# A change to a kernel

A Trainium2 kernel in raw Bass. Each change is traced through the code before it is run; then its result is given, and at the end why.

## The inputs

From the reference program:

~~~python
D_MODEL = 1024
BATCH = 1
SEQ = 512
DEPTH = 1
DEC_BATCH = 8
DEC_SEQ = 4
PAST_LEN = 1024
PAGE_SIZE = 128
NSA_HEADS = 16
NSA_GROUPS = 4
NSA_HPG = NSA_HEADS // NSA_GROUPS
NSA_DK = D_MODEL // NSA_HEADS
CMP_BLOCK = 32
CMP_STRIDE = 16
CMP_HID = 4 * NSA_DK
SEL_BLOCK = 64
N_SEL = 16
WINDOW = 512
FORCE_BONUS = 1e4
N_KV_SLOTS = 4
DIFF_HEADS = 8
DIFF_DD = D_MODEL // (2 * DIFF_HEADS)
DIFF_DV = 2 * DIFF_DD
D_FF = 4 * D_MODEL
NUM_BUCKETS = 32
MAX_DISTANCE = 128
Q_BLOCK = 128
EPS = 1e-6
NEG_INF = -1e30
TINY = 1e-30
SPLIT_SIZES = (NSA_HEADS * NSA_DK, 6 * NSA_GROUPS * NSA_DK, 3 * NSA_HEADS,
               2 * DIFF_HEADS * DIFF_DD, 2 * DIFF_HEADS * DIFF_DD, DIFF_HEADS * DIFF_DV,
               D_MODEL, D_MODEL)
SPLIT_POINTS = tuple(int(v) for v in np.cumsum(SPLIT_SIZES)[:-1])
N_IN = int(sum(SPLIT_SIZES))
kernel_name = "nsa_diffattn_gated_hybrid_step"
~~~

The reference program's inputs, by name, type and shape:

~~~text
x_prompt: float32 [1, 512, 1024]
x_sample: float32 [8, 4, 1024]
cache_nsa_kv: float32 [1, 80, 128, 4, 4, 64]
cache_diff_kv: float32 [1, 80, 128, 2, 8, 128]
cache_nsa_win: float32 [1, 8, 512, 2, 4, 64]
page_table: int32 [8, 8]
rel_bias_table: float32 [32, 24]
attn_norm: float32 [1, 1024]
w_in: float32 [1, 1024, 7728]
nsa_q_gain: float32 [1, 64]
nsa_k_gain: float32 [1, 64]
cmp_pe_k: float32 [1, 32, 64]
cmp_w1_k: float32 [1, 2048, 256]
cmp_w2_k: float32 [1, 256, 64]
cmp_pe_v: float32 [1, 32, 64]
cmp_w1_v: float32 [1, 2048, 256]
cmp_w2_v: float32 [1, 256, 64]
diff_q_gain: float32 [1, 64]
diff_k_gain: float32 [1, 64]
lambda_q1: float32 [1, 64]
lambda_k1: float32 [1, 64]
lambda_q2: float32 [1, 64]
lambda_k2: float32 [1, 64]
diff_subln: float32 [1, 128]
w_o: float32 [1, 1024, 1024]
mlp_norm: float32 [1, 1024]
w_up: float32 [1, 1024, 4096]
w_down: float32 [1, 4096, 1024]
~~~

## The kernel

This version passes the check below. Parts that the changes do not touch are left out, as marked.

~~~python
import math
from contextlib import ExitStack
import numpy as np
import concourse.bass as bass
from concourse import mybir
from concourse.alu_op_type import AluOpType as ALU
F32 = mybir.dt.float32
F32R = mybir.dt.float32r
I32 = mybir.dt.int32
ACT = mybir.ActivationFunctionType
AX = mybir.AxisListType
P = 128
# ... lines 13 to 20 left out
HEADS, GROUPS, DK = 16, 4, 64
HPG = HEADS // GROUPS
KVW = GROUPS * DK
CMP_BLOCK, CMP_STRIDE, CMP_HID = 32, 16, 256
# ... lines 25 to 35 left out
KT = D_MODEL // P
# ... lines 37 to 44 left out
    def __init__(self, eng, sem, base=0):
        self.eng, self.sem, self.base, self.n = eng, sem, base, 0
# ... lines 47 to 51 left out
class Space:
# ... lines 53 to 57 left out
    def sb(self, name, shape, dt=F32):
        return self.ctx.enter_context(self.nc.sbuf_tensor(f"{self.stage}_{name}", shape, dt))
    def top(self):
        return (SBUF_BYTES - self.nc.sbuf_bytes_remaining) // 32 * 32
    def over(self, name, shape, at, dt=F32R):
        return self.nc.alloc_sbuf_tensor_at(f"{self.stage}_{name}", shape, dt, offset=at)
# ... lines 64 to 67 left out
    def sem(self, name):
        self.sems.append(self.nc.alloc_semaphore(f"{self.stage}_{name}"))
        return self.sems[-1]
# ... lines 71 to 73 left out
class Shared:
    def __init__(self, nc, ctx):
# ... lines 76 to 79 left out
        self.late = s.sb("late", [P, D_MODEL])
# ... lines 81 to 85 left out
        self.w1_in = [s.sem(f"w1_in{k}") for k in range(2)]
        self.w1_hi, self.w1_lo, self.pages_in = s.sem("w1_hi"), s.sem("w1_lo"), s.sem("pages_in")
# ... lines 88 to 114 left out
class Ahead:
    def __init__(self, s, ctx):
        self.win = s.ctx_sb(ctx, "win", [P, 2, WINDOW // P, 2 * KVW])
# ... lines 118 to 120 left out
        self.kc = s.ctx_sb(ctx, "kc", [P, KVW])
# ... lines 122 to 126 left out
        self.lam = s.ctx_sb(ctx, "lam", [P, 4])
class FirstQuarter:
    def __init__(self, s, shared):
        P2 = 2 * GROUPS * P
        at = SBUF_BYTES - 512 - 4 * (3 * P2 + 4 * P2 // 2)
        self.s = s
        self.laid = s.over("laid2", [P, 2, GROUPS, P], at, F32)
        self.xh = s.over("xh0", [P, 2, GROUPS * P], at + 4 * P2)
        self.xl = s.over("xl0", [P, 2, GROUPS * P], at + 8 * P2)
        self.xs = s.over("xs0", [P, 2, COLS], at + 12 * P2, F32)
        self.sh = s.over("sh0", [P, 2, COLS], at + 14 * P2)
        self.sl = s.over("sl0", [P, 2, COLS], at + 16 * P2)
        self.none = s.over("none", [P, CW], at + 18 * P2)
        self.pc = s.ps("pc", [P, 2, CW])
# ... lines 141 to 147 stand in the diff
        self.tile_done = s.sem("tile_done")
# ... lines 149 to 154 stand in the diff
            for x in range(4):
                kt = 4 * y + x
                ins = pe.matmul(self.pc[32 * x:32 * x + 1, k, 0:CMP_HID], shared.pe_t[:, k, kt:kt + 1], self.raw_w1[k][:, kt, :],
                                start=y == 0, stop=y == JP // 2 - 1)
        ins.then_inc(self.pe_mm, 1)
KEY_PAGES, KEYS_AHEAD = 4, 1
N_CONSTS = 14
def constant_loads(sp, d, g):
# ... lines 163 to 165 left out
    for b in range(2):
        rows = slice(ROWS * b, ROWS * (b + 1))
# ... lines 168 to 209 left out
    rows = d["cache_nsa"].rearrange("n t (h e) -> (n t h) e", h=2)
# ... lines 211 to 215 left out
def spread(ap, n):
    return bass.AP(tensor=ap.tensor, offset=ap.offset, ap=[[0, n]] + [list(x) for x in ap.ap][-1:])
Q_N, KV_N, G_N = 0, 1024, 2560
Q_D, K_D, V_D, GA, GB = 2608, 3632, 4656, 5680, 6704
CHUNKS = (
# ... lines 221 to 228 left out
NC = len(CHUNKS)
# ... lines 230 to 237 left out
def project(nc, d, shared, early, block):
    with ExitStack() as ctx:
# ... lines 240 to 250 left out
        w, wh, wl = (x[:].rearrange("p u (k c) -> p u k c", k=KT) for x in (shared.big, shared.hi, shared.lo))
        wg = s.sb("wg", [P, KT, 48])
        gates_t = s.sb("gates_t", [48, SEQ])
        stat = s.sb("stat", [P, 2, 3, 8])
        heads_gain = s.sb("heads_gain", [P, 4, DK])
        squares = s.sb("squares", [P, D_MODEL])
        wgh = s.sb("wgh", [P, KT, 48], F32R)
        wgl = s.sb("wgl", [P, KT, 48], F32R)
# ... lines 259 to 265 left out
        gains_in, table_in, heads_in = s.sem("gains_in"), s.sem("table_in"), s.sem("heads_in")
# ... lines 267 to 271 left out
        w_in = [s.sem(f"w_in{u}") for u in range(2)]
        wg_in = s.sem("wg_in")
        w_hi, w_split = s.sem("w_hi"), s.sem("w_split")
        first_in = [s.sem(f"first_in{two}") for two in range(KT // 2)]
        first_hi, first_split, gates_split = s.sem("first_hi"), s.sem("first_split"), s.sem("gates_split")
# ... lines 277 to 282 left out
        rows = lambda t: P if t < QT else N_DEC
# ... lines 284 to 306 left out
        for n, (c, t) in enumerate(units):
# ... lines 308 to 310 left out
        def _(sp):
            for t in range(QT):
                sp.dma_start(x[:, t, :], d["x_prompt"][t * P:(t + 1) * P, :]).then_inc(x_in[t], 16)
            w_view = d["w_in"].rearrange("(k p) n -> p k n", p=P)
            for two in range(KT // 2):
                k = slice(2 * two, 2 * two + 2)
                sp.dma_start(w[:, 0, k, :], w_view[:, k, CHUNKS[0][0]:CHUNKS[0][0] + CW]).then_inc(first_in[two], 16)
# ... lines 318 to 325 stand in the diff
            sp.dma_start(shared.first_rows[:], d["decode_constants"][:, C_ALL:C_ALL + 8]).then_inc(shared.ids_in, 16)
            sp.dma_start(shared.k_gain[:], spread(d["nsa_k_gain"], P)).then_inc(shared.small_in, 16)
            for k, name in enumerate("kv"):
# ... lines 329 to 334 left out
            for n, (c, t) in enumerate(units):
                if t == 0 and FIRST_PAGES + 8 <= c < FIRST_PAGES + 10:
                    name = "kv"[c - FIRST_PAGES - 8]
                    with nc.allow_non_contiguous_dma("the position embedding, by contraction row"):
# ... lines 339 to 343 left out
                if t == QT and NC - 2 <= c < NC:
# ... lines 345 to 347 left out
                    for a in range(4):
                        for h in range(2):
                            sp.dma_start(shared.big[32 * a:32 * a + 32, 1 - k, :].rearrange("p (q h n) -> p h q n", h=2, n=CMP_HID)
                                         [:, h, :, :], w1[a, h, :, :, :]).then_inc(shared.w1_in[k], 16)
                if t == QT and c + 2 < NC:
                    sp.wait_ge(tile_done, unit_at[c, QT] + 1)
                    if c == 0:
                        sp.wait_ge(first_split, KT // 2)
                    at = CHUNKS[c + 2][0]
                    sp.dma_start(w[:, c % 2, :, :], w_view[:, :, at:at + CW]).then_inc(w_in[c % 2], 16)
# ... lines 358 to 367 left out
            shared.tiles, shared.last_place = len(units), at_place[NC - 1]
        @block.scalar
        def _(act):
            act.dma_start(ident[:], d["ident"]).then_inc(shared.ident_in, 16)
            act.dma_start(tab[0:BUCKETS, :], d["rel_bias_table"]).then_inc(table_in, 16)
# ... lines 373 to 378 stand in the diff
                    act.wait_ge(x_sq, t)
                nc.scalar.activation(squares[:], x[:, t, :], ACT.Square, accum_out=ssum[:, t:t + 1]).then_inc(x_sq, 1)
            def high_parts(k):
                act.wait_ge(x_turned, k + 1)
                nc.scalar.activation(xh[:, k, :], turn_bank(k), ACT.Copy, scale=gain[:, k:k + 1]).then_inc(x_hi, 1)
# ... lines 384 to 387 left out
            for two in range(KT // 2):
                k = slice(2 * two, 2 * two + 2)
# ... lines 390 to 392 left out
                nc.scalar.activation(wh[:, 0, k, :], w[:, 0, k, :], ACT.Copy).then_inc(first_hi, 1)
# ... lines 394 to 397 left out
            def split(c):
                act.wait_ge(w_in[c % 2], 16 * (c // 2 + (1 if c % 2 else 0)))
# ... lines 400 to 408 stand in the diff
                kind = CHUNKS[c][1] if c < NC else "gate"
                cols = 48 if c == NC else (CW if t < QT else P)
                rws = rows(t) if c == NC else P
# ... lines 412 to 415 left out
                if (c, t) == (NC - 1, QT):
                    act.wait_ge(tile_done, n + 1)
                    act.wait_ge(shared.w1_in[0], 16 * 8)
                    nc.scalar.activation(shared.hi[:, 1, :], shared.big[:, 1, :], ACT.Copy).then_inc(shared.w1_hi, 1)
                if kind in ("query", "key", "key_value"):
                    a, b = (rws, cols) if kind != "key_value" else ((P, KVW) if t < QT else (64, P))
                    act.wait_ge(tile_done, n + 1)
# ... lines 423 to 432 stand in the diff
                        act.wait_ge(stored[n % 3], store_level[n - 3])
                    nc.scalar.activation(y[0:rws, n % 3, 0:cols], ps[0:rws, t, 0:cols],
                                         ACT.Sigmoid, scale=rstd[0:rws, t:t + 1]).then_inc(bank_free[t], 1)
                if (c, t) == (NC - 1, 1):
                    act.wait_ge(early.laid_out, 1)
                    act.wait_ge(gates_mm, 1)
                    nc.scalar.activation(early.xh[:], shared.laid[:, 0:2, :, :].rearrange("p h g c -> p h (g c)"), ACT.Copy
# ... lines 440 to 449 stand in the diff
        def _(pool):
            step = Chain(pool, ids_step)
# ... lines 452 to 470 left out
        def _(dve):
# ... lines 472 to 474 left out
            nc.vector.nop().then_inc(w_split, 1)
# ... lines 476 to 481 left out
            def low_parts(k):
                dve.wait_ge(x_hi, k + 1)
                nc.vector.scalar_tensor_tensor(out=xl[:, k, :], in0=turn_bank(k), scalar=gain[:, k:k + 1],
                                               in1=xh[:, k, :].bitcast(F32), op0=ALU.mult, op1=ALU.subtract).then_inc(x_ready, 1)
            for two in range(KT // 2):
# ... lines 487 to 489 left out
                dve.wait_ge(first_hi, two + 1)
                nc.vector.tensor_tensor(wl[:, 0, k, :], w[:, 0, k, :], wh[:, 0, k, :].bitcast(F32),
                                        ALU.subtract).then_inc(first_split, 1)
# ... lines 493 to 503 left out
            step(nc.vector.tensor_scalar(rsq[:], rsq[:], 1.0 / DK, None, ALU.mult))
            def split(c):
# ... lines 506 to 514 stand in the diff
            n_sq = 0
            for n, (c, t) in enumerate(units):
                kind = CHUNKS[c][1] if c < NC else "gate"
                cols = CW if t < QT else P
                k = n % 3
                if (c, t) == (NC, QT):
                    dve.wait_ge(gates_mm, 1)
                    nc.vector.tensor_copy(gates_t[:], pt[0][0:48, :]).then_inc(gates_laid, 1)
                if (c, t) == (NC - 1, QT):
                    dve.wait_ge(shared.w1_hi, 1)
                    nc.vector.tensor_tensor(shared.lo[:, 1, :], shared.big[:, 1, :], shared.hi[:, 1, :].bitcast(F32),
                                            ALU.subtract).then_inc(shared.w1_lo, 1)
# ... lines 527 to 530 left out
                if kind in ("query", "key", "key_value"):
# ... lines 532 to 551 left out
                                            ALU.mult).then_inc(bank_free[t], 1)
                    dve.wait_ge(bank_free[t], at_place[c] + 2)
                    nc.vector.scalar_tensor_tensor(out=yv, in0=yv, scalar=rstd[0:a, t:t + 1],
# ... lines 555 to 560 stand in the diff
                if t == tiles_of(c)[-1] and c + 2 < NC:
                    split(c + 2)
            dve.wait_ge(shared.pages_in, 16 * 16)
            raw = early.raw(shared)
            for q in range(2):
                nc.vector.transpose(turned_blocks(shared.laid[:, 2 * q:2 * q + 2, :, :]), raw[:, :, q, 0:KVW]
# ... lines 567 to 569 left out
            dve.wait_ge(early.laid_out, 1)
            even, odd = two_of(shared.laid[:, 0:2, :, :].rearrange("p h g c -> p (h g c)"))
# ... lines 572 to 577 stand in the diff
            dve.wait_ge(early.s_hi, 1)
            nc.vector.tensor_tensor(early.sl[:], early.xs[:], early.sh[:].bitcast(F32), ALU.subtract).then_inc(early.s_lo, 1)
            dve.wait_ge(early.pe_mm, 1)
            half_a, half_b = early.raw_w1[0][:, 0:JP, :], early.raw_w1[0][:, JP:, :]
            nc.vector.tensor_tensor(half_a, half_a, half_b, ALU.add).then_inc(early.w_sum, 1)
# ... lines 583 to 588 stand in the diff
            pe.wait_ge(mask_row, 1)
            for j in range(4):
# ... lines 591 to 612 left out
            def full(u, place, last=False):
                samples(u, place)
                for t in range(QT):
                    pe.wait_ge(bank_free[t], place + 1)
                    for k in range(KT):
                        ins = product(u, t, k)
                    ins.then_inc(tile_done, 1)
# ... lines 620 to 625 stand in the diff
                    pe.matmul(pt[0][0:48, :], wgh[:, k, :], xh[:, k, :], start=k == 0, stop=False)
                    pe.matmul(pt[0][0:48, :], wgh[:, k, :], xl[:, k, :], start=False, stop=False)
                    ins = pe.matmul(pt[0][0:48, :], wgl[:, k, :], xh[:, k, :], start=False, stop=k == KT - 1)
                ins.then_inc(gates_mm, 1)
            def gates_rows(place):
                pe.wait_ge(bank_free[QT], place + 1)
                for k in range(KT):
                    ins = pe.matmul(ps[0:N_DEC, QT, 0:48], xsam[:, k, :], wg[:, k, :], start=k == 0, stop=k == KT - 1)
# ... lines 634 to 643 left out
            for k in range(KT // 2):
                pe.wait_ge(x_ready, k + 1)
                pe.wait_ge(first_split, k // 2 + 1)
# ... lines 647 to 656 left out
            pe.wait_ge(first_split, KT // 2)
# ... lines 658 to 667 left out
            with pe.Fori(0, NC // 2 - 1) as i:
                for u in (1, 0):
                    c = 2 * i + 2 - u
                    pe.wait_ge(w_split, c + 1)
                    full(u, c)
            gates_products()
            for u in (1, 0):
# ... lines 675 to 677 left out
                pe.wait_ge(w_split, c + 1)
# ... lines 679 to 692 left out
JP = CMP_STRIDE // 2
# ... lines 694 to 702 left out
def compress(nc, d, shared, early, block):
    with ExitStack() as ctx:
# ... lines 705 to 714 left out
        w1h, w1l, raw_w1 = ([x[:, 1 - k, :].rearrange("p (k n) -> p k n", n=CMP_HID) for k in range(2)]
                            for x in (shared.hi, shared.lo, shared.big))
        first_w1, second_w1 = [x[:, 0:JP, :] for x in raw_w1], [x[:, JP:, :] for x in raw_w1]
# ... lines 718 to 726 stand in the diff
        first_part = s.sb("first_part", [P, 2, COLS])
        ident, gain = shared.ident, shared.k_gain
        sq = s.sb("sq", [P, KVW])
        stat = s.sb("stat", [P, 3, GROUPS])
# ... lines 731 to 737 stand in the diff
        turned, x_hi, x_lo = s.sem("turned"), early.x_hi, early.x_lo
        x_sum, s_hi, s_lo = early.x_sum, early.s_hi, early.s_lo
# ... lines 740 to 744 left out
        N_PAIRS = DEC_B // 2
        N_UNITS = 2 * N_PAIRS
        N_Q = QUARTERS * N_UNITS
        PAIR_Q = 2 * QUARTERS
        XP = JP * (P + 2)
# ... lines 750 to 757 left out
        def _(sp):
# ... lines 759 to 765 left out
            for j, name in enumerate(("lambda_q1", "lambda_k1", "lambda_q2", "lambda_k2")):
                sp.dma_start(shared.lv[:, j, :], spread(d[name], P)).then_inc(shared.lv_in, 16)
            sp.dma_start(shared.gain[:], spread(d["diff_subln"], P)).then_inc(shared.lv_in, 16)
# ... lines 769 to 773 left out
            for a in range(4):
                sp.dma_start(raw[32 * a:32 * a + CHP, :, 0, :], nsa_p_tokens[a, :, :, 0:2 * KVW]).then_inc(prompt_in, 16)
# ... lines 776 to 794 left out
        def _(act):
            def split():
                act.wait_ge(w1_in[1], 16 * 8)
                nc.scalar.activation(w1h[1], raw_w1[1], ACT.Copy).then_inc(w1_hi, 1)
            def split_sum(k):
                act.wait_ge(w_sum, k + 1)
                nc.scalar.activation(wsh[k], first_w1[k], ACT.Copy).then_inc(w_sum_hi, 1)
            def high_parts(w):
                act.wait_ge(laid_out, w + 1)
                if w >= RING:
                    act.wait_ge(quarter_read, w - RING + 1)
                nc.scalar.activation(xh[w % RING], laid_rows[w % RING], ACT.Copy).then_inc(x_hi, 1)
# ... lines 807 to 818 stand in the diff
                    act.wait_ge(joined, n)
                nc.scalar.activation(first_part[:], parts_of(n, 0), ACT.Copy).then_inc(part_out, 1)
# ... lines 821 to 826 left out
            def norm(n):
                r = rows_of(n)
                act.wait_ge(row_mm, n + 1)
                if n >= 2:
                    act.wait_ge(summed, n)
                nc.scalar.activation(sq[0:r, :], pc[0:r, 0, 0:KVW], ACT.Square).then_inc(squared, 1)
                act.wait_ge(summed, n + 2)
                nc.scalar.activation(stat[0:r, 1, :], stat[0:r, 0, :], ACT.Sqrt).then_inc(rooted, 1)
            for w in range(1, N_Q):
                n, q = divmod(w - 7, QUARTERS)
                if n >= 0 and q == 0:
                    if n == 0:
                        act.wait_ge(pe_ready, 1)
                    gelu(n)
                n, q = divmod(w - 6, QUARTERS)
                if n >= 0 and q == 0:
                    if n == 0:
                        for k in range(3):
                            act.wait_ge(shared.rows_stored[k], shared.rows_level[k])
                    part(n)
# ... lines 847 to 865 stand in the diff
                nc.scalar.activation(hid_p[:, k, :], ph[:, k, 0:CMP_HID], ACT.Gelu_apprx_tanh).then_inc(hid_ready, 1)
            norm(N_UNITS)
        @block.vector
        def _(dve):
            step = Chain(dve, step_sem)
            def position_sums():
                dve.wait_ge(pe_mm, 3)
                nc.vector.tensor_copy(pe_h[:], ph[:, 5, COLS:COLS + 4]).then_inc(pe_ready, 1)
# ... lines 874 to 885 stand in the diff
            def lay_out(w):
                pair, at = divmod(w, PAIR_Q)
# ... lines 888 to 894 left out
                nc.vector.transpose(turned_blocks(laid[w % RING]), raw[:, :, at % QUARTERS, KVW * k:KVW * (k + 1)]).then_inc(laid_out, 1)
            def lay_prompt(k):
# ... lines 897 to 902 left out
                nc.vector.transpose(laid_p[k].rearrange("p (s h) (g r) -> p s g h r", h=2, r=CHP),
                                    raw[:, :, 0, KVW * k:KVW * (k + 1)]).then_inc(laid_out, 1)
# ... lines 905 to 912 left out
            def low_parts(w):
# ... lines 914 to 916 left out
                nc.vector.tensor_tensor(xl[w % RING], laid_rows[w % RING], xh[w % RING].bitcast(F32),
                                        ALU.subtract).then_inc(x_lo, 1)
            def low_sums(w):
                dve.wait_ge(s_hi, w + 1)
                nc.vector.tensor_tensor(sl[w % RING], xs[w % 2], sh[w % RING].bitcast(F32),
                                        ALU.subtract).then_inc(s_lo, 1)
            def join(n):
                dve.wait_ge(part_out, n + 1)
                if n >= 2:
                    dve.wait_ge(row_mm, n - 1)
                odd, even, both = first_part[:], parts_of(n, 1), parts_of(n, 2)
                v = hid[:, n % 2, :, :].rearrange("p h (c two) -> p h two c", two=2)
                step(nc.vector.tensor_tensor(v[:, :, 0, :], both, odd, ALU.subtract))
                nc.vector.tensor_tensor(v[:, :, 1, 0:COLS - 1], odd[:, :, 0:COLS - 1], even[:, :, 1:COLS], ALU.add)
                nc.vector.tensor_tensor(v[:, :, 0, :], v[:, :, 0, :], even, ALU.subtract).then_inc(joined, 1)
            def rows(n):
                r, k = rows_of(n), n % 2
                dve.wait_ge(row_mm, n + 1)
                if n >= 2:
                    dve.wait_ge(stored[k], STORED(n))
                if k:
                    nc.vector.tensor_copy(out[0:r, 1, :], pc[0:r, 1, 0:KVW]).then_inc(out_ready, 1)
                    return
                dve.wait_ge(squared, n // 2 + 1)
                nc.vector.tensor_reduce(stat[0:r, 0, :], sq[0:r, :].rearrange("p (g e) -> p g e", e=DK),
                                        AX.X, ALU.add).then_inc(summed, 1)
                dve.wait_ge(summed, n + 1)
                nc.vector.tensor_scalar(stat[0:r, 0, :], stat[0:r, 0, :], 1.0 / DK, EPS, ALU.mult, ALU.add).then_inc(summed, 1)
                dve.wait_ge(rooted, n // 2 + 1)
                step(nc.vector.reciprocal(stat[0:r, 2, :], stat[0:r, 1, :]))
                view = out[0:r, 0, :].rearrange("p (g e) -> p g e", e=DK)
                step(nc.vector.tensor_tensor(view, pc[0:r, 0, 0:KVW].rearrange("p (g e) -> p g e", e=DK),
                                             stat[0:r, 2, :].unsqueeze(2).to_broadcast([r, GROUPS, DK]), ALU.mult))
                nc.vector.tensor_tensor(view, view, gain[0:r, :].unsqueeze(1).to_broadcast([r, GROUPS, DK]),
                                        ALU.mult).then_inc(out_ready, 1)
            dve.wait_ge(early.tile_done, shared.tiles)
            for w in range(1, N_Q):
                n, q = divmod(w - 6, QUARTERS)
                if n >= 0 and q == 0:
# ... lines 956 to 959 left out
                    join(n)
                sums(w)
                low_parts(w)
                if w + 2 < N_Q:
# ... lines 964 to 978 stand in the diff
                if n >= 0 and q == 0:
# ... lines 980 to 991 stand in the diff
                dve.wait_ge(row_mm, N_UNITS - 1 + k)
                nc.vector.tensor_copy(hid[:, k, :, 0:P], ph[:, 4 + k, 0:CMP_HID].rearrange("p (h c) -> p h c", h=2)
                                      ).then_inc(hid_turned, 1)
            rows(N_UNITS)
            rows(N_UNITS + 1)
        @block.tensor
        def _(pe):
            def position_columns():
                pe.wait_ge(pe_copied, 4)
                for x in range(4):
                    ins = pe.matmul(ph[:, 5, COLS + x:COLS + x + 1], pe_rows[:, P * x:P * (x + 1)], ones[:, 0:1], start=True, stop=True)
                ins.then_inc(pe_mm, 1)
# ... lines 1004 to 1016 left out
            def product(n, which, q, weights, moving):
                wh, wl = weights
                if q == 0:
                    pe.matmul(ph[:, 3 * (n % 2) + which, :], none[:, 0:P], none[:], start=True, stop=False)
                for h in range(2):
                    jp = 2 * q + h
                    for ht in range(2):
# ... lines 1024 to 1026 left out
                        last = jp == JP - 1 and ht == 1
# ... lines 1028 to 1031 left out
            def chunks(n, q):
# ... lines 1033 to 1036 left out
                if (n, q) == (1, 0):
                    for t in (2, 3):
                        pe.wait_ge(early.bank_free[t], shared.last_place + 2)
                    pe.wait_ge(w1_lo, 2)
                    pe.wait_ge(pe_ready, 1)
# ... lines 1042 to 1052 left out
            pe.wait_ge(filled, 1)
            pe.wait_ge(w1_lo, 1)
            for t in (0, 1, QT):
                pe.wait_ge(early.bank_free[t], shared.last_place + 2)
            for n in range(N_UNITS):
# ... lines 1058 to 1060 left out
                for q in range(QUARTERS):
                    if q == 3 and n:
                        second(n - 1)
                    if (n, q) == (0, 3):
# ... lines 1065 to 1078 stand in the diff
                    if k and jp == JP // 2:
                        second(N_UNITS)
                    for half in range(2):
                        kt = JP * half + jp
# ... lines 1083 to 1085 left out
                        ins = pe.matmul(o, cl, w1h[k][:, kt, :], start=False, stop=jp == JP - 1 and half == 1)
                ins.then_inc(hid_mm, 1)
            def hidden_turned(k):
                pe.wait_ge(hid_ready, 2 * N_UNITS + k + 1)
                pe.wait_ge(joined, N_UNITS - 1 + k)
# ... lines 1091 to 1101 left out
def lambda_steps(nc, dve, act_exp_done, lam, lv, step, ready):
# ... lines 1103 to 1105 left out
    nc.vector.tensor_reduce(lam[:, 1:3], lv[:, 0:2, :], AX.X, ALU.add).then_inc(ready, 1)
# ... lines 1107 to 1122 left out
def prompt_attention(nc, d, shared):
    with ExitStack() as ctx:
        s = Space(nc, ctx, "pa")
        q = s.sb("q", [P, 2, QT, HPG * DK])
        ks = s.sb("ks", [P, 2, QT, 2, DK])
# ... lines 1128 to 1154 left out
        part = shared.late[:, 0:4 * DK].rearrange("p (h b e) -> p h b e", h=2, b=2)
# ... lines 1156 to 1180 left out
        N = NH + GROUPS * NG
# ... lines 1182 to 1497 left out
        def _(act):
# ... lines 1499 to 1504 left out
            def fill_copy(x):
# ... lines 1506 to 1510 left out
                nc.scalar.activation(out, ps_t[:, r % 2, 0:out.shape[1]], ACT.Copy).then_inc(copied["act"], 1)
            def wide_copy(x):
# ... lines 1513 to 1515 left out
                nc.scalar.activation(o_t[:], x.wide, ACT.Copy).then_inc(wide_copied, 1)
            def copy(x):
# ... lines 1518 to 1521 left out
                for a, entry in enumerate(x.turns):
                    if copier_of(entry) == "act":
                        r, w = TURN[entry], P * len(x.values)
                        act.wait_ge(turned, r + 1)
                        nc.scalar.activation(x.p_t[a][:, 0:w], ps_t[:, r % 2, 0:w], ACT.Copy).then_inc(copied["act"], 1)
# ... lines 1527 to 1564 left out
        def _(dve):
# ... lines 1566 to 1580 left out
            def cmp_most(g):
# ... lines 1582 to 1585 left out
                nc.vector.tensor_tensor(rows, rows, cmp_max[:].unsqueeze(2).to_broadcast([P, QT * HPG, CHP]),
                                        ALU.subtract).then_inc(cmp_ready, 1)
# ... lines 1588 to 1736 left out
    shared = np.clip(np.minimum(c0 + CMP_BLOCK, s0 + SEL_BLOCK) - np.maximum(c0, s0), 0, None)
# ... lines 1738 to 1759 left out
    at = 2 * DEC_T * i + SEQ + DEC_T * b
# ... lines 1761 to 1764 left out
def decode_attention(nc, d, shared):
    with ExitStack() as ctx:
# ... lines 1767 to 1795 left out
        part, o_d = last_difference(shared)[0:2]
# ... lines 1797 to 1821 left out
        N = len(STEPS)
# ... lines 1823 to 1838 left out
        after = lambda table, n: {g + n: i for g, i in table.items()}
# ... lines 1840 to 1855 left out
        level = [owner[:g + 1].count(owner[g]) for g in range(N)]
# ... lines 1857 to 1873 left out
        def _(sp):
            def load_new(i):
                new = slice(2 * DEC_T * i, 2 * DEC_T * (i + 1))
                split = lambda ap: ap.rearrange("(b t) e -> t b e", b=2)
                sp.dma_start(sel_n, split(d["nsa_s"][new, 2 * KVW:4 * KVW])).then_inc(new_in, 16)
                sp.dma_start(win_n, d["win_s"][2 * i:2 * i + 2, WINDOW - DEC_T:WINDOW, :].rearrange("b t e -> t b e")
                             ).then_inc(new_in, 16)
                sp.dma_start(dk_n, split(d["diff_s"][new, 0:1024])).then_inc(new_in, 16)
# ... lines 1882 to 1965 left out
        def _(pe):
# ... lines 1967 to 2022 left out
            def multiply(g):
                i, kind, k, m = STEPS[g]
                tile = slot[:, g % 4, :]
                pe.wait_ge(copied[owner[g]], level[g])
# ... lines 2027 to 2167 left out
        def _(dve):
# ... lines 2169 to 2171 left out
            def lowest(kind, piece, out, in0, in1, last=None):
# ... lines 2173 to 2178 left out
                else:
                    ins.then_inc(last, 1)
# ... lines 2181 to 2242 left out
            for g in range(TAIL):
# ... lines 2244 to 2296 left out
                if g in NSA_AT:
# ... lines 2298 to 2303 left out
                    nc.vector.tensor_reduce(o_n[:], part[:, 0:P].rearrange("p (g e) -> p e g", e=DK), AX.X, ALU.add).then_inc(nsa_out, 1)
                    dve.wait_ge(nsa_out, i + 1)
                if g in DIFF_AT:
# ... lines 2307 to 2316 left out
                    nc.vector.tensor_reduce(rr[:, 6:7], part[:, 0:DV], AX.X, ALU.add).then_inc(o_sq, 1)
# ... lines 2318 to 2327 left out
WS = 2048
PAIR = TOKENS // 2
def finish(nc, d, shared):
    with ExitStack() as ctx:
# ... lines 2332 to 2339 left out
        wh = s.sb("wh", [P, 2, WS], F32R)
        wl = s.sb("wl", [P, 2, WS], F32R)
# ... lines 2342 to 2353 left out
        part, o_d, rr = last_difference(shared)
# ... lines 2355 to 2362 left out
        w_in = [s.sem(f"w_in{k}") for k in range(2)]
        wo_hi, wo_lo, w_hi, w_split = s.sem("wo_hi"), s.sem("wo_lo"), s.sem("w_hi"), s.sem("w_split")
# ... lines 2365 to 2374 left out
        rows = lambda t: P if t < QT else N_DEC
# ... lines 2376 to 2401 left out
        def _(sp):
            def load(n):
                if n >= 2:
                    sp.wait_ge(w_split, n - 1)
                src, k = piece(n)
                sp.dma_start(w[:, n % 2, :].rearrange("p (k c) -> p k c", k=k), src).then_inc(w_in[n % 2], 16)
# ... lines 2408 to 2421 left out
            sp.dma_start(gain[:], spread(d["mlp_norm"], P)).then_inc(consts_in, 16)
# ... lines 2423 to 2429 left out
            for part, cols in enumerate(Y_PARTS):
                for t in range(TT):
                    sp.wait_ge(y_ready, TT * part + t + 1)
# ... lines 2433 to 2440 left out
        def _(pool):
# ... lines 2442 to 2445 left out
            for b in range(DEC_B):
                pool.wait_ge(w_hi, 3 + 3 * b)
# ... lines 2448 to 2450 left out
        def _(act):
            def wo_high(*strips):
                for q in strips:
                    act.wait_ge(wo_in[0 if q < 4 else q // 2 - 1], 16)
                    nc.scalar.activation(wo_strip(wo_h, q), raw_strip(q), ACT.Copy).then_inc(wo_hi, 1)
            def split(n):
                act.wait_ge(w_in[n % 2], 16)
                nc.scalar.activation(wh[:, n, :], w[:, n, :], ACT.Copy).then_inc(w_hi, 1)
            def split_ahead(u, n, done, level):
                act.wait_ge(w_in[u], 8 * n + (16 if u == 0 else 8))
                act.wait_ge(done, level)
                nc.scalar.activation(wh[:, u, :], w[:, u, :], ACT.Copy).then_inc(w_hi, 1)
            def high_parts(what, t):
                for k in range(2):
                    r = TURN[what, t, k]
                    act.wait_ge(turned, r + 1)
                    nc.scalar.activation(th[:, 4 * k:4 * k + 4, P * t:P * t + rows(t)],
                                         ps[:, 6 + r % 2, 0:4 * rows(t)].rearrange("p (k c) -> p k c", k=4),
                                         ACT.Copy).then_inc(t_hi, 1)
# ... lines 2470 to 2501 left out
            for half in range(2):
# ... lines 2503 to 2514 left out
                last = 1 if half else 0
# ... lines 2516 to 2519 left out
        def _(dve):
# ... lines 2521 to 2554 left out
            def norm(t, k):
                v = 2 * t + k
                if v >= 2:
                    dve.wait_ge(turned, TURN["h", (v - 2) // 2, k] + 1)
                if v == 0:
                    dve.wait_ge(turned, TURN["o", 1, 1] + 1)
                    dve.wait_ge(consts_in, 16)
                nc.vector.scalar_tensor_tensor(out=normed[k][0:rows(t), :], in0=h[0:rows(t), t, CW * k:CW * (k + 1)],
                                               scalar=rstd[0:rows(t), t:t + 1], in1=gain[0:rows(t), CW * k:CW * (k + 1)],
                                               op0=ALU.mult, op1=ALU.mult).then_inc(normed_out, 1)
            def split(n):
                dve.wait_ge(w_hi, n + 1)
                nc.vector.tensor_tensor(wl[:, n, :], w[:, n, :], wh[:, n, :].bitcast(F32), ALU.subtract).then_inc(w_split, 1)
# ... lines 2568 to 2639 left out
            for half in range(2):
# ... lines 2641 to 2665 left out
                last = 1 if half else 0
# ... lines 2667 to 2819 left out
        shared = Shared(nc, ctx)
# ... lines 2821 to 2879 left out
~~~

## The check

Each version is built for the chip and then run in the instruction-level simulator with its race detector on. The run must end, and the outputs must be finite and agree with the reference within bounds. A version can fail by a data race, a semaphore race, a deadlock, NaN or inf, wrong values, a read of memory that it has not written, or a refusal by the build. The simulator fills memory that was never written with NaN and refuses most reads of bytes that still belong to an earlier tile.

## Change 1, to the kernel above

~~~diff
--- before.py
+++ after.py
@@ -141,7 +141,9 @@
         sums = s.over("w_sums", [P, 2, KT * CW], shared.big_at)
         self.raw_w1 = [shared.big[:, 1 - k, :].rearrange("p (k n) -> p k n", n=CMP_HID) for k in range(2)]
         self.w_sums = [sums[:, 1 - k, :].rearrange("p (k n) -> p k n", n=CMP_HID) for k in range(2)]
+        self.pe_rows, self.ones = shared.late[:, 0:4 * P], shared.late[:, 4 * P:5 * P]
         self.filled, self.pe_mm, self.laid_out = s.sem("filled"), s.sem("pe_mm"), s.sem("laid_out")
+        self.pe_copied = s.sem("pe_copied")
         self.w_sum, self.w_sum_hi, self.w_sum_lo = s.sem("w_sum"), s.sem("w_sum_hi"), s.sem("w_sum_lo")
         self.x_hi, self.x_lo, self.x_sum = s.sem("x_hi"), s.sem("x_lo"), s.sem("x_sum")
         self.s_hi, self.s_lo = s.sem("s_hi"), s.sem("s_lo")
@@ -149,6 +151,12 @@
         self.bank_free = [s.sem(f"bank_free{t}") for t in range(TT)]
     def raw(self, shared):
         return shared.first[:].rearrange("p (b s e) -> p b s e", b=4, s=4)
+    def copy_position(self, act):
+        act.wait_ge(self.pe_mm, 2)
+        act.wait_ge(self.filled, 3)
+        for x in range(4):
+            act.activation(self.pe_rows[32 * x:32 * x + 1, :].rearrange("p (k n) -> p k n", k=2),
+                           self.pc[32 * x:32 * x + 1, :, 0:CMP_HID], ACT.Copy).then_inc(self.pe_copied, 1)
     def position_rows(self, pe, shared, k):
         pe.wait_ge(shared.w1_in[k], 16 * 8)
         for y in range(JP // 2):
@@ -318,8 +326,6 @@
             for j in range(4):
                 sp.dma_start(x[32 * j:32 * j + 32, QT, :], d["x_sample"]).then_inc(x_in[QT], 16)
             sp.dma_start(w[:, 1, :, :], w_view[:, :, CHUNKS[1][0]:CHUNKS[1][0] + CW]).then_inc(w_in[1], 16)
-            for j, name in enumerate(("nsa_q_gain", "diff_q_gain", "diff_k_gain", "nsa_k_gain")):
-                sp.dma_start(heads_gain[:, j, :], spread(d[name], P)).then_inc(heads_in, 16)
             sp.dma_start(wg[:], w_view[:, :, G_N:G_N + 48]).then_inc(wg_in, 16)
             sp.dma_start(shared.table[:], d["page_table"]).then_inc(shared.table_in, 16)
             sp.dma_start(shared.page_ids[:], spread(d["page_table"], P)).then_inc(shared.ids_in, 16)
@@ -373,6 +379,8 @@
             act.dma_start(hot, d["bucket_hot"]).then_inc(table_in, 16)
             with nc.allow_non_contiguous_dma("a column of gains"):
                 act.dma_start(gain[:], d["attn_norm"].rearrange("(k p) -> p k", p=P)).then_inc(gains_in, 16)
+            for j, name in enumerate(("nsa_q_gain", "diff_q_gain", "diff_k_gain", "nsa_k_gain")):
+                act.dma_start(heads_gain[:, j, :], spread(d[name], P)).then_inc(heads_in, 16)
             def square(t):
                 act.wait_ge(x_in[t], 16 if t < QT else 64)
                 if t:
@@ -400,9 +408,6 @@
                 if c >= 2:
                     act.wait_ge(tile_done, TT * (at_place[c - 2] + 1))
                 nc.scalar.activation(wh[:, c % 2, :, :], w[:, c % 2, :, :], ACT.Copy).then_inc(w_hi, 1)
-            split(1)
-            act.wait_ge(wg_in, 16)
-            nc.scalar.activation(wgh[:], wg[:], ACT.Copy).then_inc(w_hi, 1)
             act.wait_ge(x_rstd, 2)
             n_sq = 0
             for n, (c, t) in enumerate(units):
@@ -423,10 +428,24 @@
                     if n_sq >= 2:
                         act.wait_ge(summed, 2 * (n_sq - 1))
                     nc.scalar.activation(sq[0:a, n_sq % 2, 0:b], ps[0:a, t, 0:b], ACT.Square).then_inc(squared, 1)
+                    if n == 1:
+                        act.wait_ge(w_in[1], 16)
+                        nc.scalar.activation(wh[:, 1, 0:KT // 2, :], w[:, 1, 0:KT // 2, :], ACT.Copy).then_inc(first_hi, 1)
                     act.wait_ge(summed, 2 * n_sq + 2)
                     nc.scalar.activation(stat[0:a, n_sq % 2, 1, 0:b // DK], stat[0:a, n_sq % 2, 0, 0:b // DK],
                                          ACT.Sqrt).then_inc(rooted, 1)
+                    if n == 1:
+                        nc.scalar.activation(wh[:, 1, KT // 2:, :], w[:, 1, KT // 2:, :], ACT.Copy).then_inc(w_hi, 1)
+                    if n == 3:
+                        act.wait_ge(wg_in, 16)
+                        nc.scalar.activation(wgh[:], wg[:], ACT.Copy).then_inc(w_hi, 1)
                     n_sq += 1
+                if (c, t) == (NC - 1, 2):
+                    act.wait_ge(early.w_sum, 1)
+                    nc.scalar.activation(early.w_sums[0][:, JP:, :], early.raw_w1[0][:, 0:JP, :], ACT.Copy
+                                         ).then_inc(early.w_sum_hi, 1)
+                if (c, t) == (NC - 1, 3):
+                    early.copy_position(act)
                 if kind == "gate":
                     act.wait_ge(tile_done, n + 1)
                     if n >= 3:
@@ -440,10 +459,6 @@
                                          ).then_inc(early.x_hi, 1)
                     act.wait_ge(early.x_sum, 1)
                     nc.scalar.activation(early.sh[:], early.xs[:], ACT.Copy).then_inc(early.s_hi, 1)
-                if (c, t) == (NC - 1, 2):
-                    act.wait_ge(early.w_sum, 1)
-                    nc.scalar.activation(early.w_sums[0][:, JP:, :], early.raw_w1[0][:, 0:JP, :], ACT.Copy
-                                         ).then_inc(early.w_sum_hi, 1)
                 if t == tiles_of(c)[-1] and c + 2 < NC:
                     split(c + 2)
         @block.gpsimd
@@ -506,9 +521,9 @@
                 dve.wait_ge(w_hi, c + 1 if c >= 2 else 1)
                 nc.vector.tensor_tensor(wl[:, c % 2, :, :], w[:, c % 2, :, :], wh[:, c % 2, :, :].bitcast(F32),
                                         ALU.subtract).then_inc(w_split, 1)
-            split(1)
-            dve.wait_ge(w_hi, 2)
-            nc.vector.tensor_tensor(wgl[:], wg[:], wgh[:].bitcast(F32), ALU.subtract).then_inc(gates_split, 1)
+            def split_second(ks, ready, level, done):
+                dve.wait_ge(ready, level)
+                nc.vector.tensor_tensor(wl[:, 1, ks, :], w[:, 1, ks, :], wh[:, 1, ks, :].bitcast(F32), ALU.subtract).then_inc(done, 1)
             dve.wait_ge(heads_in, 64)
             for j in range(2):
                 step(nc.vector.tensor_scalar(heads_gain[:, j, :], heads_gain[:, j, :], SCALE, None, ALU.mult))
@@ -555,6 +570,12 @@
                                                    in1=heads_gain[0:a, row:row + 1, :].to_broadcast([a, g, DK]),
                                                    op0=ALU.mult, op1=ALU.mult).then_inc(y_ready, 1)
                     n_sq += 1
+                    if n == 1:
+                        split_second(slice(0, KT // 2), first_hi, KT // 2 + 1, first_split)
+                        split_second(slice(KT // 2, KT), w_hi, 1, w_split)
+                    if n == 3:
+                        dve.wait_ge(w_hi, 2)
+                        nc.vector.tensor_tensor(wgl[:], wg[:], wgh[:].bitcast(F32), ALU.subtract).then_inc(gates_split, 1)
                 elif kind == "plain":
                     nc.vector.tensor_scalar(y[:, k, 0:cols], ps[:, t, 0:cols], rstd[:, t:t + 1], None,
                                             ALU.mult).then_inc(bank_free[t], 1)
@@ -572,6 +593,8 @@
             nc.vector.tensor_tensor(early.xs[:].rearrange("p h (x r) -> p (h x) r", r=16), even, odd, ALU.add).then_inc(early.x_sum, 1)
             nc.vector.transpose(turned_blocks(early.laid), raw[:, :, 2, 0:KVW]).then_inc(early.laid_out, 1)
             nc.vector.memset(early.none[:].bitcast(F32), 0.0).then_inc(early.filled, 1)
+            nc.vector.memset(early.pe_rows, 0.0).then_inc(early.filled, 1)
+            nc.vector.memset(early.ones, 1.0).then_inc(early.filled, 1)
             dve.wait_ge(early.x_hi, 1)
             nc.vector.tensor_tensor(early.xl[:], shared.laid[:, 0:2, :, :].rearrange("p h g c -> p h (g c)"), early.xh[:].bitcast(F32),
                                     ALU.subtract).then_inc(early.x_lo, 1)
@@ -583,6 +606,10 @@
             dve.wait_ge(early.w_sum_hi, 1)
             nc.vector.tensor_tensor(early.w_sums[0][:, 0:JP, :], half_a, early.w_sums[0][:, JP:, :].bitcast(F32), ALU.subtract
                                     ).then_inc(early.w_sum_lo, 1)
+            dve.wait_ge(shared.w1_in[1], 16 * 8)
+            dve.wait_ge(early.pe_mm, 2)
+            half_a, half_b = early.raw_w1[1][:, 0:JP, :], early.raw_w1[1][:, JP:, :]
+            nc.vector.tensor_tensor(half_a, half_a, half_b, ALU.add).then_inc(early.w_sum, 1)
         @block.tensor
         def _(pe):
             pe.wait_ge(table_in, 32)
@@ -620,6 +647,8 @@
                     if last and t == 1:
                         pe.wait_ge(shared.small_in, 16 * (3 + 2 * 8))
                         early.position_rows(pe, shared, 0)
+                    if last and t == 2:
+                        early.position_rows(pe, shared, 1)
             def gates_products():
                 pe.wait_ge(gates_split, 1)
                 for k in range(KT):
@@ -718,9 +747,8 @@
         w_sums = early.w_sums
         wsl, wsh = [x[:, 0:JP, :] for x in w_sums], [x[:, JP:, :] for x in w_sums]
         w2, pe_t = shared.w2, shared.pe_t
-        pe_rows = s.sb("pe_rows", [P, 4 * P])
+        pe_rows, ones = early.pe_rows, early.ones
         pe_h = s.sb("pe_h", [P, 4])
-        ones = s.sb("ones", [P, P])
         hid = s.sb("hid", [P, 2, 2, CW])
         hid_p = s.sb("hid_p", [P, 2, CMP_HID])
         none = early.none
@@ -731,7 +759,7 @@
         out = s.sb("out", [P, 2, KVW])
         ph = s.ps("ph", [P, 6, CW])
         pc = early.pc
-        filled, pe_mm, pe_copied, pe_ready = early.filled, early.pe_mm, s.sem("pe_copied"), s.sem("pe_ready")
+        filled, pe_mm, pe_copied, pe_ready = early.filled, early.pe_mm, early.pe_copied, s.sem("pe_ready")
         w1_in, w1_hi, w1_lo = shared.w1_in, shared.w1_hi, shared.w1_lo
         w_sum, w_sum_hi, w_sum_lo, laid_out = early.w_sum, early.w_sum_hi, early.w_sum_lo, early.laid_out
         raw_in, prompt_in = [s.sem(f"raw_in{u}") for u in range(QUARTERS)], s.sem("prompt_in")
@@ -807,12 +835,6 @@
             def high_sums(w):
                 act.wait_ge(x_sum, w + 1)
                 nc.scalar.activation(sh[w % RING], xs[w % 2], ACT.Copy).then_inc(s_hi, 1)
-            def position():
-                act.wait_ge(pe_mm, 2)
-                act.wait_ge(filled, 3)
-                for x in range(4):
-                    nc.scalar.activation(pe_rows[32 * x:32 * x + 1, :].rearrange("p (k n) -> p k n", k=2),
-                                         pc[32 * x:32 * x + 1, :, 0:CMP_HID], ACT.Copy).then_inc(pe_copied, 1)
             def part(n):
                 act.wait_ge(quarter_read, QUARTERS * (n + 1))
                 if n:
@@ -847,19 +869,16 @@
                 high_parts(w)
                 high_sums(w)
                 if w == 1:
+                    split_sum(1)
                     split()
-                if w == 2:
-                    position()
-                if w == 3:
-                    split_sum(1)
                 n, q = divmod(w - 10, QUARTERS)
                 if n >= 0 and q == 0 and n % 2 == 0:
                     norm(n)
-            norm(N_UNITS - 2)
-            part(N_UNITS - 1)
             for k in range(2):
                 act.wait_ge(laid_out, N_Q + k + 1)
                 nc.scalar.activation(xph[k][:, :, 0:P], laid_p[k], ACT.Copy).then_inc(x_hi, 1)
+            norm(N_UNITS - 2)
+            part(N_UNITS - 1)
             gelu(N_UNITS - 1)
             for k in range(2):
                 act.wait_ge(hid_mm, k + 1)
@@ -874,12 +893,6 @@
             def split():
                 dve.wait_ge(w1_hi, 2)
                 nc.vector.tensor_tensor(w1l[1], raw_w1[1], w1h[1].bitcast(F32), ALU.subtract).then_inc(w1_lo, 1)
-            def sum_weights(k):
-                if k:
-                    dve.wait_ge(w1_in[1], 16 * 8)
-                dve.wait_ge(w1_lo, k + 1)
-                dve.wait_ge(pe_mm, k + 1)
-                nc.vector.tensor_tensor(first_w1[k], first_w1[k], second_w1[k], ALU.add).then_inc(w_sum, 1)
             def split_sum(k):
                 dve.wait_ge(w_sum_hi, k + 1)
                 nc.vector.tensor_tensor(wsl[k], first_w1[k], wsh[k].bitcast(F32), ALU.subtract).then_inc(w_sum_lo, 1)
@@ -964,15 +977,11 @@
                     lay_out(w + 2)
                 else:
                     lay_prompt(w + 2 - N_Q)
-                if w == 1:
-                    nc.vector.memset(pe_rows[:], 0.0).then_inc(filled, 1)
-                    nc.vector.memset(ones[:], 1.0).then_inc(filled, 1)
                 low_sums(w)
                 if w == 2:
                     split()
                 if w == 3:
                     position_sums()
-                    sum_weights(1)
                 if w == 4:
                     split_sum(1)
                 n, q = divmod(w - 10, QUARTERS)
@@ -980,12 +989,11 @@
                     rows(n)
             for x in xp:
                 nc.vector.memset(x[:, :, P:P + 2].bitcast(F32), 0.0)
-            rows(N_UNITS - 2)
             for k in range(2):
                 dve.wait_ge(x_hi, N_Q + k + 1)
                 nc.vector.tensor_tensor(xpl[k][:, :, 0:P], laid_p[k], xph[k][:, :, 0:P].bitcast(F32), ALU.subtract).then_inc(x_lo, 1)
-                if k == 0:
-                    join(N_UNITS - 1)
+            rows(N_UNITS - 2)
+            join(N_UNITS - 1)
             rows(N_UNITS - 1)
             for k in range(2):
                 dve.wait_ge(turned, k + 1)
@@ -1065,14 +1073,12 @@
                         position_columns()
                     if q >= ahead:
                         chunks(n, q)
-                    if (n, q) == (0, 0):
-                        early.position_rows(pe, shared, 1)
                     chunk_sums(n, q)
             def hidden_prompt(k):
                 pe.wait_ge(x_lo, N_Q + k + 1)
                 pe.wait_ge(joined, N_UNITS - 1)
                 o = ph[:, k, 0:CMP_HID]
-                pe.matmul(o, ones[:], pe_rows[:, CMP_HID * k:CMP_HID * (k + 1)], start=True, stop=False)
+                pe.matmul(o, ones, pe_rows[:, CMP_HID * k:CMP_HID * (k + 1)], start=True, stop=False)
                 for jp in range(JP):
                     if k and jp == 2:
                         hidden_turned(0)
~~~

### Trace

1. Hunks in order.
   - FirstQuarter: `pe_rows`, `ones` become views of `shared.late` columns 0:512 and 512:640; new semaphore `pe_copied`.
   - `copy_position`: ACT copies four rows of `pc` into `pe_rows`.
   - Four `heads_gain` loads move from the SP queue to the ACT queue (`heads_in`).
   - ACT `split(1)` and the `wgh` copy move to n == 1 (in halves, `first_hi` then `w_hi`) and n == 3; the `w_sum` copy moves ahead of the sigmoid at (NC-1, 2); `copy_position` runs at (NC-1, 3).
   - DVE: `split_second`, with the `wgl` subtract at n == 3; memsets of `early.pe_rows` and `ones`; an in-place sum of `raw_w1[1]` (`w_sum`).
   - PE: `position_rows(pe, shared, 1)` after t == 2 of the last chunk.
   - compress: `position`, `sum_weights` and two memsets go; ACT `split_sum(1)` moves from w == 3 to before `split()` at w == 1; the `xph` copies and `xpl` subtracts move ahead of the last `norm`, `part`, `rows` and `join`.

2. `heads_gain`. There are four loads of +16 on `heads_in`, and DVE waits `heads_in, 64` before scaling. The queue changes and the total does not. ACT may issue a plain DMA: the Trainium skill (DMA page) lists SP/ACT as HWDGE issuers. Closed.

3. Does chunk 1's split keep its counts? The skill's PSUM page calls the ScalarE and VectorE queues strict FIFO.
   - `first_hi` reaches KT // 2 = 4 in the opening loop. The half at n == 1 makes it 5, and DVE waits `KT // 2 + 1` = 5.
   - ACT's second half makes `w_hi` 1, `wgh` makes it 2, and `split(2)` at the end of chunk 0 makes it 3. DVE waits 1, 2 and `c + 1` = 3.
   - `w_split` is 1 after the nop and 2 after the second half. PE's first loop trip has c = 1 and waits 2. The first half was issued earlier on the same DVE queue, and it also ticks `first_split` to 5. The printed SP and PE waits of 4 on `first_split` are for chunk 0 and are met by the same in-order producer.
   The counts agree.

4. Can the waits around n == 1 lock? ACT does Square, then the first half (after `w_in[1]` 16), then waits `summed`, does Sqrt, then the second half. DVE meets `squared` and produces `summed`, meets `rooted`, and only then waits `first_hi` 5 and `w_hi` 1. Nothing ACT needs is behind those two waits. At n == 3 the `wgh` copy follows the Sqrt, and `wgl` follows `y_ready`. No cycle appears. This relies on chunk 0 being a query chunk; the `CHUNKS` table is left out, though `Q_N` = 0 points to it.

5. Position rows for k = 1. PE waits `shared.w1_in[1]` 128 after t == 2. SP issues w1 loads under `if t == QT and NC - 2 <= c < NC`; its exact wait is left out. `full` calls `samples` first, so the sample tile of chunk NC-1 precedes t == 2 on PE, and a wait on that tile can be met. Output goes to `pc[..., 1, 0:256]`, bank 1 of `pc`. The later user of `pc`, `second(n)`, comes after `position_columns`, which waits `pe_copied, 4`. Closed on the printed lines.

6. Does ACT at (NC-1, 2) and (NC-1, 3) wait on something behind itself? The wait `w_sum` 1 needs DVE past its units, `x_hi` 1, `s_hi` 1 (both from ACT at t = 1) and `pe_mm` 1 (PE after t = 1). `copy_position` needs `pe_mm` 2 (PE after t = 2) and `filled` 3, whose three memsets stand before `dve.wait_ge(early.x_hi, 1)`. None needs the sigmoid of t = 2 or 3 if chunk NC-1 is a gate chunk, whose kind is not printed. The other project-time users of `late`, if any, are left out; the printed users are in the attention stages.

7. New DVE tail, k = 1. The lines are `dve.wait_ge(shared.w1_in[1], 16 * 8)`, `dve.wait_ge(early.pe_mm, 2)`, then `tensor_tensor(half_a, half_a, half_b, ALU.add)` with `half_a = early.raw_w1[1][:, 0:JP, :]`. This overwrites rows 0..7 of `raw_w1[1]` (JP = 8) in place. The removed `sum_weights` had three waits: `w1_in[1]`, `w1_lo, k + 1` and `pe_mm, k + 1`. The `w1_lo` wait, level 2 for k = 1, is not carried over. Who still needs the unsummed rows?

8. compress keeps, on ACT, `split()`: wait `w1_in[1]`, then `activation(w1h[1], raw_w1[1], ACT.Copy)`. It covers all 16 contraction slices. DVE's `split()` waits `w1_hi` 2 and writes `w1l[1] = raw_w1[1] - w1h[1]`. No printed line makes `w1h[1]` earlier: in project only `shared.hi[:, 1, :]`, which is k = 0, is filled at (NC-1, QT). For k = 0 both parts are ordered before the sum: ACT takes the `hi` copy there, then DVE the `lo` subtract in its loop, and DVE adds only in its tail. For k = 1 the sum comes first.

9. Is that order certain or a race? ACT at w == 1 now runs `split_sum(1)` then `split()`. `split_sum(1)` waits `w_sum, 2`, the increment of the new add. So ACT's read follows the add on every schedule. It is ordered, hence no race, and `w1h[1][:, 0:8]` receives A + B instead of A.

10. The second half is also lost. `w_sums` is laid by `s.over("w_sums", [P, 2, KT * CW], shared.big_at)`, with the same indexing `1 - k` as `raw_w1` over `shared.big`. Taking `big_at` as the place of `big` (its line is left out), `wsh[1] = w_sums[1][:, JP:]` lies on `raw_w1[1][:, JP:]`. `split_sum(1)` writes the rounded sum there before `split()` reads it. Then slices 8..15 hold round(A + B) as well. The finding of step 9 stands without this one.

11. Does the wrong weight reach an output? `chunks` at (1, 0) waits `w1_lo` 2, the gate for the k = 1 weights, and `hidden_prompt(1)` multiplies by `w1h[k][:, kt, :]` for every kt. A + B in place of A changes the value-side compressed hidden states by order one. All data is finite and written, so no NaN follows. The level `w1_lo` 2 is still reached, so nothing hangs.

12. End of compress. The `xph` copies formerly stood after `part(N_UNITS - 1)`, which waits `quarter_read, QUARTERS * N_UNITS`. Now only `laid_out` precedes them. Should `xph` or `xpl` lie over the ring buffers, PE could still be reading them. Their allocation is left out, but the pad memset over `xp` was already unguarded by that wait, which argues against such an overlap. This stays possible, not shown. As for a lock, `join(N_UNITS - 1)` needs `part_out`, which ACT gives after `xph`; `xph` needs only `laid_out`. No cycle.

13. Weighing: the counts, banks and waits of the project hunks close. The certain fault is the in-place sum of `raw_w1[1]` ahead of `split()`, made deterministic by `split_sum(1)` before it. A race at the `xph` move is only possible. The forecast is finite, wrong compressed values.

Verdict before the run: it gives wrong values (chance of passing: 4 in 100).

### Result

The version failed with a data race.

~~~text
RaceCondition: Single-core race (core 0)
READ(all_big) without proper synchronization with prior op WRITE(cm_w_sums_56) which is Activation instruction #160, but this READ is only synchronized with Activation instructions through #151.
Prior Instruction I-2540 : ACT Activation wait:S[cm_w_sum]>=2 out=[dt.float32r@cm_w_sums_56_set+2048:[[8192, 128], [1, 2048]]] in=[dt.float32@all_big_set:[[8192, 128], [1, 2048]], 0, 1, 0] func=ActivationFunctionType.Copy  update:S[cm_w_sum_hi]++1
Current Instruction I-2542 : ACT Activation wait:S[all_w1_in1]>=128 out=[dt.float32r@all_hi_set:[[8192, 128], [1, 4096]]] in=[dt.float32@all_big_set:[[8192, 128], [1, 4096]], 0, 1, 0] func=ActivationFunctionType.Copy  update:S[all_w1_hi]++1
~~~

## Trying a fix

Steps 7 to 10 found the fault: I-2540, #160, is `split_sum(1)` writing `w_sums[1][:, JP:]` over the half of `all_big` that `split()`, I-2542, reads, synchronized only through #151. Both parts of `w1[1]` must precede the in-place sum, so sum and `split_sum(1)` return to w == 3.

~~~diff
--- before.py
+++ after.py
@@ -607,8 +607,4 @@
             nc.vector.tensor_tensor(early.w_sums[0][:, 0:JP, :], half_a, early.w_sums[0][:, JP:, :].bitcast(F32), ALU.subtract
                                     ).then_inc(early.w_sum_lo, 1)
-            dve.wait_ge(shared.w1_in[1], 16 * 8)
-            dve.wait_ge(early.pe_mm, 2)
-            half_a, half_b = early.raw_w1[1][:, 0:JP, :], early.raw_w1[1][:, JP:, :]
-            nc.vector.tensor_tensor(half_a, half_a, half_b, ALU.add).then_inc(early.w_sum, 1)
         @block.tensor
         def _(pe):
@@ -870,6 +866,7 @@
                 high_sums(w)
                 if w == 1:
+                    split()
+                if w == 3:
                     split_sum(1)
-                    split()
                 n, q = divmod(w - 10, QUARTERS)
                 if n >= 0 and q == 0 and n % 2 == 0:
@@ -983,4 +980,7 @@
                 if w == 3:
                     position_sums()
+                    dve.wait_ge(w1_in[1], 16 * 8)
+                    dve.wait_ge(w1_lo, 2)
+                    nc.vector.tensor_tensor(first_w1[1], first_w1[1], second_w1[1], ALU.add).then_inc(w_sum, 1)
                 if w == 4:
                     split_sum(1)
~~~

The sum now follows `w1_lo` 2, itself behind `w1_hi` 2, and `position_sums` already waits `pe_mm` 3. ACT's `w_sum` 2 then orders its overwrite after its own read. ACT gives `x_hi` and `s_hi` of w == 3 before waiting, so no cycle appears. Counts and space stay equal. The remaining risk is the earlier `xph` copies, whose buffers are placed on left-out lines and which the stopped run never reached. Chance of passing: 77 in 100.

The patched version failed with a data race.

~~~text
RaceCondition: Single-core race (core 0)
WRITE(pa_mix) without proper synchronization with prior op READ(cm_out) that updates all_cmp_stored0 to 80, but this WRITE only waited on all_cmp_stored0 >= 64. The prior op is SDMA packets on HWDGE queue of SP (qSPDynamicHW) engines 0,1,2,3,4,5,6,7,8,9,10,11,12,13,14,15 (#225 on engine 0).
Prior Instruction I-2359 :  SP DMACopy wait:S[cm_out_ready]>=9 out=[dt.float32@scratch_kc_p_set:[[256, 32], [1, 256]]] in=[dt.float32@cm_out_set:[[512, 32], [1, 256]]] queue=qSPDynamicHW mode=Copy oob_is_err=True cce_op=AluOpType.bypass single_packet=False ant_dge_precooked=True  update:S[all_cmp_stored0]+=16
[cut]
~~~

### A second try, on top of the first

The first fault is gone: the run now reaches the attention stage, and another race that it hid shows. `rows(N_UNITS)` is the ninth `out_ready`, since N_UNITS = 2 * (8 // 2) = 8; I-2359 then stores `cm_out`, raising `all_cmp_stored0` from 64 to 80. The write of `pa_mix` waited only for 64. Its instruction is cut from the message and its allocation left out. Change 1 dropped `pe_rows` (4 * 128 * 4 = 2048 bytes) and `ones` (512 bytes) from compress, in front of `hid` and `out`, so `out` likely slid 2560 bytes down under `mix`. A repair can wait for 80 or keep the bytes apart. The writer's waits are not printed, so the two gaps are held at their old places, while the position rows stay in `late`.

~~~diff
--- before.py
+++ after.py
@@ -745,5 +745,7 @@
         w2, pe_t = shared.w2, shared.pe_t
         pe_rows, ones = early.pe_rows, early.ones
+        s.sb("gap_rows", [P, 4 * P])
         pe_h = s.sb("pe_h", [P, 4])
+        s.sb("gap_ones", [P, P])
         hid = s.sb("hid", [P, 2, 2, CW])
         hid_p = s.sb("hid_p", [P, 2, CMP_HID])
~~~

Each later tensor of compress returns to the offset it had in the passing version, where `out` and `mix` met no unordered access, and the space total equals the old one. Nothing touches the gaps, and no wait or count changes. The risk left is the new use of `late`, which attention writes again as `part`, and the earlier `xph` copies; the run passed compress without a report on either. Chance of passing: 82 in 100.

The patched version passed the check.

The pass confirms both tries together; the patched version was not run on a chip. The first try said that steps 7 to 10 found the fault. They found the wrong weights, which the patch also mends, but not the race that the message reports. The restored order cures the weight fault, and the gaps keep the old offsets without a new wait. That `out` and `mix` shared bytes is reported by the second message. The offsets are on left-out lines, but the two gaps are all that the last patch changes, so its pass bears out that the removed allocations brought the two together. The writer of `mix` still has the wait for 64, which is enough only while the layout keeps the two apart. Given up are the early k = 1 add, the early `split_sum(1)` and 2560 freed bytes. The `late` and `xph` hunks were not tested alone.

## Why change 1 failed

A read of bytes that an earlier instruction of the same engine wrote needs a wait that orders it after that write, directly or through other waits, or an explicit drain; queue order does not count as completion. The message shows the rule. The Trainium skill's VectorE page measured same-engine read-after-write as stale on DVE, and in one ScalarE case, an accumulator output used as scale.

Before the change `split()` ran first on ACT, DVE's add waited for `w1_lo` at level 2, and `split_sum(1)` waited for that add. Its overwrite thus came after the read.

The second fault has the reverse direction. A write over bytes that a DMA still reads must be ordered after that DMA, as by a wait for the count that includes it, or its tensor must lie elsewhere. A removed allocation can move later tensors under writers whose waits were enough for the old layout.

A chip would get wrong weights from change 1 whichever bytes the race delivers: the add ordered before `split()` already puts A + B into slices 0 to 7 of `w1h[1]` (not run).

The trace in hindsight. Step 9 stopped too soon: "ACT's read follows the add on every schedule. It is ordered, hence no race". That is true of the DVE add, which `w_sum, 2` orders, but step 10 then found a second writer, `split_sum(1)` itself. Step 10 went wrong: it wrote that slices 8 to 15 "hold round(A + B) as well", taking ACT issue order as completion order. The printed lines showed no wait on `w_sum_hi` between the two calls, and `w1_in[1]` concerns only the load. Step 13 repeated the error by calling only the `xph` move a possible race.

The wrong-value fault of steps 8, 9 and 11 is real in the code but was not run to an output; the race was reported first. The patched version lacks it, since its add waits `w1_lo` 2. The `xph` move of step 12 stays in the patched version, which passed.

Step 1 listed the two buffers that became views of `shared.late`, but no step asked what their removal from compress did to the offsets of the tensors after them. The second run showed a race of that kind.

To carry over. When two instructions on one engine are swapped, compare the bytes the new first one writes, through every overlaid name, with what the next one reads, and require a semaphore wait or an explicit drain that orders the read after that write. When an allocation is removed, check also what the tensors after it now share bytes with.
